# A change to a kernel

A Trainium2 kernel in raw Bass for eight cores. Each change is traced through the code before it is run; then its result is given, and at the end why.

## The inputs

From the reference program:

~~~python
D_MODEL = 1024
BATCH = 8
SEQ = 4096
DEPTH = 4
N_META = 16
N_MIXERS = 3
D_FF = 2816
NORMS_PER_LAYER = 6
RMS_EPS = 1e-6
CONV_WIDTH = 3
GLA_HEADS = 4
GLA_DK = D_MODEL // 2
GLA_DV = D_MODEL
GLA_HK = GLA_DK // GLA_HEADS
GLA_HV = GLA_DV // GLA_HEADS
GLA_RANK = 16
GLA_GATE_NORMALIZER = 16.0
GLA_CHUNK = 64
GLA_IN = 2 * GLA_DK + 2 * GLA_DV + GLA_RANK
SB_HEADS = 16
SB_HEAD_DIM = D_MODEL // SB_HEADS
SB_BLOCK = 128
N_A = (DEPTH + 2) // 3
N_B = (DEPTH + 1) // 3
N_C = DEPTH // 3
kernel_name = 'hybrid_conv_gla_stickbreaking_macaron'
def setup_inputs(seed: int = 0) -> dict:
    key = jax.random.key(seed)
    ks = jax.random.split(key, 16)
    f32 = jnp.float32
    nrm = lambda kk, shape, fan_in: jax.random.normal(kk, shape, f32) * (fan_in ** -0.5)
    return {
        'x': jax.random.normal(ks[0], (BATCH, SEQ, D_MODEL), f32),
        'meta_tokens': jax.random.normal(ks[1], (N_META, D_MODEL), f32),
        'norm_gains': 1.0 + 0.05 * jax.random.normal(ks[2], (DEPTH, NORMS_PER_LAYER, D_MODEL), f32),
        'ffn_w_in': nrm(ks[3], (DEPTH, 2, D_MODEL, 2 * D_FF), D_MODEL),
        'ffn_w_out': nrm(ks[4], (DEPTH, 2, D_FF, D_MODEL), D_FF),
        'conv_w_in': nrm(ks[5], (N_A, D_MODEL, 3 * D_MODEL), D_MODEL),
        'conv_w': nrm(ks[6], (N_A, CONV_WIDTH, D_MODEL), CONV_WIDTH),
        'conv_w_out': nrm(ks[7], (N_A, D_MODEL, D_MODEL), D_MODEL),
        'gla_w_in': nrm(ks[8], (N_B, D_MODEL, GLA_IN), D_MODEL),
        'gla_w_gate_up': nrm(ks[9], (N_B, GLA_RANK, GLA_DK), GLA_RANK),
        'gla_b_gate': 0.1 * jax.random.normal(ks[10], (N_B, GLA_DK), f32),
        'gla_norm': 1.0 + 0.05 * jax.random.normal(ks[11], (N_B, GLA_HV), f32),
        'gla_w_out': nrm(ks[12], (N_B, GLA_DV, D_MODEL), GLA_DV),
        'sb_w_in': nrm(ks[13], (N_C, D_MODEL, 3 * D_MODEL), D_MODEL),
        'sb_w_out': nrm(ks[14], (N_C, D_MODEL, D_MODEL), D_MODEL),
    }
~~~

## The kernel

This version passes the check below. Parts that the changes do not touch are left out, as marked.

~~~python
import bisect
import heapq
import numpy as np
import concourse.bass as bass
import concourse.mybir as mybir
from concourse.bass_utils import run_bass_kernel_spmd
F32 = mybir.dt.float32
BF16 = mybir.dt.bfloat16
ALU = mybir.AluOpType
AF = mybir.ActivationFunctionType
D = 1024
DFF = 2816
NMETA = 16
EPS = 1e-6
TAIL = 16
# ... lines 16 to 23 stand in the diff
    def __init__(self, name):
        self.name = name
        self.w = []
        self.rd = []
        self.prev = []
        self.sem = None
        self.ndma = 0
        self.lo = 0
# ... lines 32 to 38 stand in the diff
        self.ops = []
# ... lines 40 to 49 stand in the diff
        o.seq = len(self.ops)
        o.key = self.pos if self.key is None else self.key
        if self.key is None and eng in ("act", "dve", "pool"):
            o.key -= self.BONUS
        o.dur = dur
        o.lat = lat
# ... lines 56 to 61 stand in the diff
        for b in w:
            if b.w or b.rd:
                b.prev = b.w + b.rd
            deps.update(b.prev)
            b.w = [o]
            b.rd = []
        for b in wp:
            if b.rd:
                b.prev = b.w + b.rd
                b.w = []
                b.rd = []
            deps.update(b.prev)
            b.w.append(o)
        for b in r:
            b.rd.append(o)
        deps.discard(o)
        if after is not None:
            deps.add(after)
        o.deps = deps
# ... lines 81 to 86 stand in the diff
            if self.hook is not None:
                self.hook()
        return o
# ... lines 90 to 92 left out
    def alias(self, new, old):
        for b in new:
            prev = []
            for a in old:
                if a.lo < b.hi and b.lo < a.hi:
                    prev += a.w + a.rd if (a.w or a.rd) else a.prev
            b.w = []
            b.rd = []
            b.prev = list(dict.fromkeys(prev))
# ... lines 102 to 104 left out
    def schedule(self):
# ... lines 106 to 110 left out
        for o in ops:
            for d in o.deps:
                d.succ.append(o)
        fut = {e: [] for e in ENGS}
# ... lines 115 to 120 stand in the diff
        order = []
        n = len(ops)
        while len(order) < n:
# ... lines 124 to 138 left out
            _, s = heapq.heappop(av[e])
            o = ops[s]
            o.start = t
            if e == "sp":
                free[e] = t + o.dur
# ... lines 144 to 149 stand in the diff
            xl = self.XLAT[e]
# ... lines 151 to 162 left out
    def emit(self):
# ... lines 164 to 167 left out
        for e in ENGS[:4]:
            esem[e] = len(sems)
            sems.append(nc.alloc_semaphore("e_" + e))
        bufsem = {}
        for o in order:
            if o.eng == "sp" and o.buf.sem is None:
                o.buf.sem = len(sems)
                sems.append(nc.alloc_semaphore("d_%s_%d" % (o.buf.name, len(sems))))
        ns = len(sems)
        cnt = {e: 0 for e in ENGS}
        known = {e: np.zeros(ns, np.int64) for e in ENGS}
        waits = []
        for o in order:
# ... lines 181 to 183 left out
            for d in o.deps:
                if d.eng == "pe" and e == "pe":
                    continue
                s, v = (d.buf.sem, d.val) if d.eng == "sp" else (esem[d.eng], d.val)
# ... lines 188 to 193 left out
            for s, (v, d) in lst:
# ... lines 195 to 198 left out
                d.waited = True
                out.append((s, d))
            out.reverse()
            waits.append(out)
# ... lines 203 to 209 left out
        cnt = {e: 0 for e in ENGS}
        for o in order:
            if o.eng != "sp":
                if o.waited:
                    cnt[o.eng] += 1
                o.cnt = cnt[o.eng]
        E = {"pe": nc.tensor, "act": nc.scalar, "dve": nc.vector, "pool": nc.gpsimd, "sp": nc.sync}
        nw = 0
        for o, ws in zip(order, waits):
            eng = E[o.eng]
            tg = [(sems[s], d.val if d.eng == "sp" else d.cnt) for s, d in ws]
            nw += len(tg)
            for s, v in tg[:-1]:
                eng.wait_ge(s, v)
# ... lines 224 to 228 left out
            if o.eng == "sp":
                ins.then_inc(sems[o.buf.sem], 16)
            elif o.waited:
                ins.then_inc(sems[esem[o.eng]], 1)
        last = {}
        for o in order:
            if o.eng == "sp":
                last[o.buf.sem] = o.val
        for s, v in last.items():
            nc.sync.wait_ge(sems[s], v)
        print("built: ops=%d waits=%d sems=%d modelled us=%.1f busy=%s" % (
            len(order), nw, ns, self.makespan / 1000,
            {e: round(sum(o.dur for o in order if o.eng == e) / 1000) for e in ENGS}))
def build(L, phases=None, plan_only=False):
# ... lines 243 to 249 stand in the diff
    x_d = din("x", (L, D))
    meta_d = din("meta_tokens", (NMETA, D))
# ... lines 252 to 265 left out
    KINDS = []
# ... lines 267 to 271 left out
    def idram(name, shape, dt=BF16):
        return nc.dram_tensor(name, list(shape), dt, kind="Internal").ap()
# ... lines 274 to 276 left out
    for t in range(NT):
        T = Tile()
        T.t = t
        T.t0 = 512 * t
        T.n = 512 if t < NT - 1 else 528
        T.blocks = [(i, 128 * i, 128) for i in range(4)]
        T.splits = [(0, 512)]
        T.chains = [(T.t0, 256), (T.t0 + 256, 256)]
        if T.n > 512:
            T.blocks.append((4, 512, TAIL))
            T.splits = [(0, 256), (256, 272)]
# ... lines 288 to 294 stand in the diff
    cur = [base]
    span = {}
    def at(name, shape, dt, off=None):
        f = int(np.prod(shape[1:])) * mybir.dt.size(dt)
        f = (f + 31) // 32 * 32
        if off is None:
            off = cur[0]
            cur[0] += f
            assert cur[0] <= nc.sbuf_usable_end, (name, cur[0])
        t = nc.alloc_sbuf_tensor_at(name, list(shape), dt, offset=off)
        span[name] = (off, off + f)
        return t
    def bind(bufs, *names):
        for b in bufs:
            b.lo = min(span[n][0] for n in names)
            b.hi = max(span[n][1] for n in names)
    def full(t):
        return t[tuple(slice(None) for _ in t.shape)]
# ... lines 313 to 317 left out
    gcol = full(at("gcol", (128, 8, 32), F32))
# ... lines 319 to 325 left out
    hres = [full(at("hres%d" % i, (128, D), F32)) for i in range(2)]
    xn = [full(at("xn%d" % i, (128, D), BF16)) for i in range(2)]
    xnT = [full(at("xnT%d" % i, (128, 8, 528), BF16)) for i in range(2)]
    hid = full(at("hid", (128, 22, 528), BF16))
# ... lines 330 to 336 stand in the diff
        cur[0] = X0
# ... lines 338 to 358 left out
    wgu = full(at("wgu", (32, 512), BF16))
# ... lines 360 to 373 stand in the diff
    def bank(i):
        return pp[i // 2][:, (i % 2) * 512:(i % 2) * 512 + 512]
    cB = Buf("const")
    gcB = Buf("gcol")
# ... lines 378 to 381 left out
    hresB = [Buf("hres") for _ in range(2)]
    xnB = [Buf("xn") for _ in range(2)]
    xnTB = [[Buf("xnT") for _ in range(5)] for _ in range(2)]
    hidB = [[Buf("hid%d" % m), Buf("hid%d" % m)] for m in range(22)]
# ... lines 386 to 392 stand in the diff
    stgB = [Buf("stg%d" % i) for i in range(2)]
    hid2B = [[Buf("hid2_%d" % m), Buf("hid2_%d" % m)] for m in range(22)]
    cvoB = [Buf("cvo%d" % i) for i in range(2)]
    convBufs = stgB + cvoB + [x for y in hid2B for x in y]
    wguB, aB, m01B, kdTB, sgmB, ogB = Buf("wgu"), Buf("a"), Buf("m01"), Buf("kdT"), Buf("sgm"), Buf("og")
    SstB = [Buf("Sst") for _ in range(4)]
    SbfB = [[Buf("Sbf") for _ in range(4)] for _ in range(2)]
# ... lines 400 to 422 stand in the diff
    def rot(name, n):
        i = rr.get(name, -1) + 1
        rr[name] = i
        return i % n
    def pe(mms, r, w):
        calls = []
        dur = 0.0
        for kind, a, b, c, st, sp in mms:
            N = int(np.prod(a.shape[1:]))
            if kind == "T":
                calls.append(("transpose", dict(out=a, in_=b, identity=c)))
                dur += 90.0
            else:
                calls.append(("matmul", dict(out=a, lhsT=b, rhs=c, start=st, stop=sp, skip_group_check=True)))
                dur += max(N / 2.4 + 3.0, 90.0)
        return g.op("pe", calls, r=r, w=w, dur=dur, lat=60.0)
    def nfree(ap):
        return int(np.prod(ap.shape[1:]))
    def act(out, in_, func, r, w, wp=(), bias=None, scale=None, accum=None):
        kw = dict(out=out, in_=in_, func=func)
        ex = 0.0
        if bias is not None:
            kw["bias"] = bias
            if not isinstance(bias, float):
                ex = 93.0
        if scale is not None:
            kw["scale"] = scale
        if accum is not None:
            kw["accum_out"] = accum
        if accum is not None:
            ex += 190.0
        return g.op("act", [("activation", kw)], r=r, w=w, wp=wp, dur=nfree(in_) / 1.2 + 60 + ex, lat=130.0)
# ... lines 455 to 464 stand in the diff
        return g.op("sp", [("dma_start", dict(out=out, in_=in_))], r=r, w=w, wp=wp, dur=350.0, nbytes=nb, buf=buf, after=after)
# ... lines 466 to 470 left out
    def bank2():
        if ps["p"] % 2:
            ps["p"] += 1
        i = ps["p"] % ps["n"]
        ps["p"] += 2
        return pp[i // 2][:, :], [bankB[i], bankB[i + 1]]
# ... lines 477 to 485 left out
        kind, l, j = KINDS[p]
# ... lines 487 to 496 left out
        w.gi = gi
# ... lines 498 to 505 left out
        if kind in ("gla", "sb"):
# ... lines 507 to 520 left out
    def scale_op(eng, out, in_, gain, r, w=(), wp=()):
# ... lines 522 to 532 left out
        else:
# ... lines 534 to 540 stand in the diff
        own = dst is None
# ... lines 542 to 606 left out
    def h_load(p, T, b, off, nb, dst, dB, after=None):
        ps_, rb = h_src(p, T, b, off, nb)
        for src, a, z in ps_:
# ... lines 610 to 613 left out
        l2, l2B = col()
        act(l2[0:nb], l1[0:nb], AF.Exp, [l1B], [l2B], scale=-0.5)
        return l2, l2B
    def pre_stats(p, T, b, off, nb, spare=False):
        i = rot("hin", 2)
        if spare and rot("spare", 4) > 1:
            hin, hinB = tmp, tmpB
# ... lines 621 to 633 stand in the diff
                scalar1=rs[0:nb], scalar2=None, op0=ALU.mult)
        return k
    def pre_T(slot, b, off, nb, k, on_pe=False):
        if on_pe:
            pb, pB = bank1()
# ... lines 639 to 649 left out
        p, T, slot = job.p, job.T, job.slot
# ... lines 651 to 669 left out
    def post(p, T, b, off, nb, py, pyB, gr, grB, after=None):
# ... lines 671 to 675 left out
        ss, ssB = col()
        act(tmp[k].bitcast(BF16)[0:nb, 0:D], py[0:nb, :], AF.Square, pyB, [tmpB[k], ssB], accum=ss[0:nb])
# ... lines 678 to 684 stand in the diff
            dma(h_d[gb, 0:nb, :], hres[i][0:nb, :], hresB[i], r=[hresB[i]], w=[hB[gb]])
# ... lines 686 to 689 left out
    def hb(m, off, n, hB_=None):
        hB_ = hidB if hB_ is None else hB_
        r = []
        if off < 256:
            r.append(hB_[m][0])
        if off + n > 256:
            r.append(hB_[m][1])
        return r
    def parts_of(job):
        if job.part == "O":
# ... lines 700 to 705 stand in the diff
            quad, bl = bl[:4], bl[4:]
# ... lines 707 to 714 left out
        for T, hd, hdB, b, off, nb in bl:
# ... lines 716 to 732 left out
    def mm8(dst, dB, wap, wB, xs, xB, m=128):
        for q in range(2):
            pe([("M", dst, wap[:, k, 0:m], xs(k), k == 0, k == 7) for k in range(4 * q, 4 * q + 4)], r=[wB] + xB, w=[dB])
    def xB_of(job, c0, n, slot=None):
        bl = (job.T if slot in (None, job.slot) else job.T2).blocks
        return [xnTB[job.slot if slot is None else slot][b] for b, off, nb in bl if off < c0 + n and off + nb > c0]
    def ffn_body(job):
# ... lines 740 to 745 stand in the diff
            if not first:
                return ring_load(w, i)
            if i not in pend:
                a = rot("ring", 8)
                b = rot("ring", 8)
                assert b == a + 1
                u = i // 2
                convert(p, ("in", ffn_in_d[KINDS[p][1], KINDS[p][2]], u), ("dve", "pool", "act"), (ring[:, a:a + 2, :], [ringB[a], ringB[b]]))
                for q, z in ((2 * u, a), (2 * u + 1, b)):
                    pend[q] = (ring[:, z, :].rearrange("p (k n) -> p k n", k=8), ringB[z])
            return pend.pop(i)
# ... lines 757 to 799 left out
        yield from out_proj(job, 22, wl)
# ... lines 801 to 806 stand in the diff
            pool("memset", [], haloB[hi], n=16, ap=halo[:, hi, :, :], constant=0.0)
        wl = []
        for fc in range(8):
            ws = [ring_load(w, part * 8 + fc) for part in (1, 2, 0)]
            wl.append(res_load(w.cout, w.coutB, fc))
            for c0, n in T.splits:
# ... lines 813 to 825 left out
                uB = uxB[ui]
                acopy(cs, pc, [pcB], [csB])
                pool("tensor_copy", [haloB[hi][fc]], [], [uB], n=2, out=u[:, 0:2], in_=halo[:, hi, fc, :])
                dve("tensor_tensor", [csB, phB], [], [uB], n=n, out=u[:, 2:2 + n], in0=ph, in1=cs, op=ALU.mult)
# ... lines 830 to 836 stand in the diff
                yield
        for _ in out_proj(job, 8, wl):
# ... lines 839 to 865 left out
    def gla_body(job):
        p, T, s = job.p, job.T, job.slot
# ... lines 868 to 875 left out
        for c0, n in T.splits:
# ... lines 877 to 880 left out
        for which, v in ((0, qv), (1, kv_)):
# ... lines 882 to 892 left out
        def front(b, off, nb):
# ... lines 894 to 899 left out
            E = sg[k][0:nb, 0:512]
# ... lines 901 to 988 left out
        if T.t == NT - 1:
# ... lines 990 to 1009 stand in the diff
            for c in range(8):
                wc, wcB = ring_load(w, 8 * which + c)
                hc = 8 * which + c
                for c0, n in T.splits:
                    pb, pB = bank1()
                    xs = lambda k: xnT[s][:, k, c0:c0 + n]
                    mm8(pb[:, 0:n], pB, wc, wcB, xs, xB_of(job, c0, n))
# ... lines 1017 to 1052 stand in the diff
        wl = []
# ... lines 1054 to 1056 left out
        yield from out_proj(job, 8, wl)
    def attention(T, k0, k1):
# ... lines 1059 to 1145 stand in the diff
                    yield
# ... lines 1147 to 1155 left out
    def job(p, t, part=None):
        jb = Job()
        jb.p, jb.T, jb.part, jb.T2, jb.slot = p, tiles[t], part, None, 0
        kind = KINDS[p][0]
# ... lines 1160 to 1176 stand in the diff
    seq = []
    SB = next((p for p in phases if KINDS[p][0] == "sb"), None)
# ... lines 1179 to 1181 left out
    else:
        i = phases.index(SB)
        zp = phases[i - 1] if i > 0 else None
        for p in phases[:max(i - 1, 0)]:
            seq += [job(p, t) for t in range(NT)]
        after = phases[i + 1:]
        st2 = []
# ... lines 1189 to 1199 stand in the diff
            waited = 0.0
# ... lines 1201 to 1205 left out
            while len(st2) < total:
# ... lines 1207 to 1239 left out
                elif k == "O":
                    jb = job(SB, t, "O")
                    if pos < a1[t]:
                        waited += a1[t] - pos
                        pos = a1[t]
                    jb.aend = pos
# ... lines 1246 to 1252 stand in the diff
                    bdone[t] = pos
# ... lines 1254 to 1257 left out
            return waited, st2
        rho = max(lin - tail - head, 0.3 * lin) / sum(wts)
        if PL['rho']:
            rho *= PL['rho']
        for _ in range(1 if PL['rho'] else 60):
            waited, st2 = plan(rho)
            if waited < 20e3:
# ... lines 1265 to 1267 left out
        build.rho = rho
        seq += st2
        pos = 0.0
        bend, obeg = [0.0] * NT, [0.0] * NT
# ... lines 1272 to 1278 stand in the diff
        e = 0.0
# ... lines 1280 to 1302 left out
    for ap, val, pat, cm, cmp in ((Ub, 1.0, [[-1, 128]], 1, ALU.is_ge), (Vb, 1.0, [[1, 128]], -1, ALU.is_gt), (Mincl, -1.0 / 16, [[1, 128]], -1, ALU.is_ge)):
# ... lines 1304 to 1311 left out
        pb, pB = bank1()
# ... lines 1313 to 1322 left out
    for i, jb in enumerate(seq):
# ... lines 1324 to 1333 left out
    for i, _ in enumerate(pre_gen(seq[0])):
        if i == 1:
            g.key = g.pos + 1.0
    g.key = None
# ... lines 1338 to 1352 left out
    for i, jb in enumerate(seq):
# ... lines 1354 to 1359 left out
            need_units(LAST)
# ... lines 1361 to 1367 stand in the diff
            finish_attention(jb.T.t)
# ... lines 1369 to 1378 left out
        for _ in jb.body(jb):
# ... lines 1380 to 1400 left out
def kernel(**inputs):
    x = np.ascontiguousarray(inputs["x"], dtype=np.float32)
    B, L, _ = x.shape
    key = (L, 12)
    if key not in _CACHE:
# ... lines 1406 to 1415 left out
~~~

## The check

Each version is built for the chip and then run in the instruction-level simulator with its race detector on. The run must end, and the outputs must be finite and agree with the reference within bounds. A version can fail by a data race, a semaphore race, a deadlock, NaN or inf, wrong values, a read of memory that it has not written, or a refusal by the build. The simulator fills memory that was never written with NaN and refuses most reads of bytes that still belong to an earlier tile. The race detector takes semaphore waits and drains, with what follows from them, as order. Queue order serves between TensorE's matmuls and transposes, except in the row-tile case below; on another engine it does not order a compute instruction's write after an earlier compute instruction's read, whatever the distance. It also counts as data races, when nothing orders them, two engines on one PSUM bank and 32-partition quadrant, reads included; two matmuls from different row tiles of one tiling mode into one bank and quadrant; and two Pool instructions in which different Q7 cores both read or both write the same 16 partitions, the cores being counted from each operand's start partition. A wait on an engine's compute instruction covers its earlier compute instructions. Most reads of SBUF or PSUM bytes last written under another tensor's name are refused, padding included.

## Change 1, to the kernel above

~~~diff
--- before.py
+++ after.py
@@ -16,8 +16,13 @@
 GLA_ORDER = "TMFO"
 LATE = (5000.0, 6000.0, 9000.0)
 AEND = 16e3
+RATE = dict(ffn=1.0, out22=1.0, out8=1.0, conv=1.0, sb=1.0)
+LPOOL = True
+GPS = True
+SCRATCH = 32
+XNACT = True
 AHEAD = 25e3
-PL = dict(z=400e3, b=250e3, o=15e3, c=20e3, thru=0, hold=0, rho=0.92)
+PL = dict(z=400e3, b=250e3, o=15e3, c=20e3, thru=0, hold=1, rho=0.96)
 ENGS = ("pe", "act", "dve", "pool", "sp")
 class Buf:
     __slots__ = ("name", "w", "rd", "prev", "sem", "ndma", "lo", "hi")
@@ -32,7 +37,7 @@
         self.hi = 1 << 30
 class Op:
     __slots__ = ("eng", "calls", "deps", "key", "seq", "dur", "lat", "nbytes", "buf", "val", "succ", "ndep",
-                 "ready", "start", "fin", "idx", "snap", "cnt", "waited")
+                 "ready", "start", "fin", "idx", "snap", "cnt", "waited", "port")
 class Graph:
     def __init__(self, nc):
         self.nc = nc
@@ -40,10 +45,12 @@
         self.pos = 0.0
         self.key = None
         self.lastpe = None
+        self.wpos = 0.0
+        self.rate = 1.0
         self.mainpos = []
         self.mainpe = []
         self.hook = None
-    def op(self, eng, calls, r=(), w=(), wp=(), dur=100.0, lat=60.0, nbytes=0, buf=None, after=None):
+    def op(self, eng, calls, r=(), w=(), wp=(), dur=100.0, lat=60.0, nbytes=0, buf=None, after=None, port=False):
         o = Op()
         o.eng = eng
         o.calls = calls
@@ -56,6 +63,7 @@
         o.nbytes = nbytes
         o.buf = buf
         o.waited = False
+        o.port = port
         deps = set()
         for b in r:
             deps.update(b.w)
@@ -81,6 +89,7 @@
         self.ops.append(o)
         if eng == "pe" and self.key is None:
             self.pos += dur
+            self.wpos += dur * self.rate
             self.lastpe = o
             self.mainpos.append(self.pos)
             self.mainpe.append(o)
@@ -115,6 +124,7 @@
         av = {e: [] for e in ENGS}
         free = {e: 0.0 for e in ENGS}
         dmafree = 0.0
+        portfree = 0.0
         for o in ops:
             if o.ndep == 0:
                 heapq.heappush(fut[o.eng], (0.0, o.key, o.seq))
@@ -144,6 +154,10 @@
                 dmafree = max(dmafree, t + o.dur) + o.nbytes / 300.0
                 o.fin = dmafree + 1900.0
             else:
+                if o.port:
+                    t = max(t, portfree)
+                    portfree = t + o.dur
+                    o.start = t
                 free[e] = t + o.dur
                 o.fin = t + o.dur + o.lat
             order.append(o)
@@ -243,7 +257,7 @@
     NP = L + NMETA
     NT = L // 512
     assert L % 512 == 0
-    nc = bass.Bass("TRN2", target_bir_lowering=False)
+    nc = bass.Bass("TRN2", target_bir_lowering=False, dynamic_dma_scratch_size=SCRATCH)
     g = Graph(nc)
     def din(name, shape):
         return nc.dram_tensor(name, list(shape), F32, kind="ExternalInput").ap()
@@ -288,7 +302,6 @@
             T.chains = [(T.t0, 176), (T.t0 + 176, 176), (T.t0 + 352, 176)]
         tiles.append(T)
     NB = 4 * NT + 1
-    NKB = 2 * NT + 1
     h_d = idram("h_scr", [NB, 128, D], F32)
     hB = [Buf("h%d" % i) for i in range(NB)]
     base = (nc.sbuf_base + 63) // 64 * 64
@@ -330,7 +343,6 @@
     sg = [full(at("sg%d" % i, (128, 528), F32)) for i in range(4)]
     ux = [full(at("ux%d" % i, (128, 530), F32)) for i in range(2)]
     tmp = [full(at("tmp%d" % i, (128, D), F32)) for i in range(2)]
-    junk = [full(at("junk", (128, D), BF16))]
     X0 = cur[0]
     XEND = nc.sbuf_usable_end
     def region():
@@ -360,14 +372,14 @@
     a_aug = full(at("a_aug", (32, 528), BF16))
     m01 = full(at("m01", (128, 4, 128), BF16))
     region()
-    NE = 3
+    NE, NTT, NG, NKV = 6, 4, 1, 5
     ee = [full(at("ee%d" % i, (128, 1024), F32)) for i in range(NE)]
-    tt = [full(at("tt%d" % i, (128, 512), F32)) for i in range(2)]
+    tt = [full(at("tt%d" % i, (128, 512), F32)) for i in range(NTT)]
     La = [full(at("La%d" % i, (128, 512), BF16)) for i in range(2)]
-    Ga = [full(at("Ga%d" % i, (128, 512), F32)) for i in range(2)]
-    wa = [full(at("wa%d" % i, (128, 1024), BF16)) for i in range(2)]
-    NKV = 5
-    kv = [full(at("kv%d" % i, (128, 3, 2, 256), BF16)) for i in range(NKV)]
+    Ga = [full(at("Ga%d" % i, (128, 512), F32)) for i in range(NG)]
+    NW = 3
+    wa = [full(at("wa%d" % i, (128, 1024), BF16)) for i in range(NW)]
+    kv = [full(at("kv%d" % i, (128, 3, 512), BF16)) for i in range(NKV)]
     qa = [full(at("qa%d" % i, (128, 256), BF16)) for i in range(2)]
     oT = full(at("oT", (128, 8, 528), BF16))
     pp = [nc.alloc_psum_tensor("pp%d" % i, [128, 1024], F32) for i in range(4)]
@@ -386,7 +398,6 @@
     sgB = [Buf("sg") for _ in range(4)]
     uxB = [Buf("ux") for _ in range(2)]
     tmpB = [Buf("tmp") for _ in range(2)]
-    junkB = [Buf("junk")]
     haloB = [[Buf("halo") for _ in range(8)] for _ in range(2)]
     sttB = [Buf("st") for _ in range(64)]
     bankB = [Buf("bank%d" % i) for i in range(8)]
@@ -400,23 +411,25 @@
     LgB, eqB, qgB, kgB, kdB, vsbB, sgtB, attTB, ogTB = [[Buf("gl") for _ in range(2)] for _ in range(9)]
     glaBufs = [wguB, aB, m01B, kdTB, sgmB, ogB] + SstB + SbfB[0] + SbfB[1] + LgB + eqB + qgB + kgB + kdB + vsbB + sgtB + attTB + ogTB
     eeB = [Buf("ee") for _ in range(NE)]
-    ttB, LaB, GaB, waB, qaB = [[Buf("at") for _ in range(2)] for _ in range(5)]
+    LaB, qaB = [[Buf("at") for _ in range(2)] for _ in range(2)]
+    waB = [Buf("wa") for _ in range(NW)]
+    ttB = [Buf("tt") for _ in range(NTT)]
+    GaB = [Buf("Ga") for _ in range(NG)]
     oTB = [Buf("oT") for _ in range(8)]
     kvB = [Buf("kv") for _ in range(NKV)]
     for i in range(2):
         bind([stgB[i]], "stg%d" % i)
         bind([cvoB[i]], "cvo%d" % i)
         for nm, bs in (("Lg", LgB), ("eq", eqB), ("qg", qgB), ("kg", kgB), ("kd", kdB), ("vsb", vsbB), ("sgt", sgtB), ("attT", attTB), ("ogT", ogTB),
-                       ("tt", ttB), ("La", LaB), ("Ga", GaB), ("wa", waB), ("qa", qaB)):
+                       ("La", LaB), ("qa", qaB)):
             bind([bs[i]], nm + str(i))
         bind(SbfB[i], "Sbf%d" % i)
     bind([x for y in hid2B for x in y], "hid2")
     for nm, bs in (("wgu", [wguB]), ("a_aug", [aB]), ("m01", [m01B]), ("kdT", [kdTB]), ("sgm", [sgmB]), ("og", [ogB]), ("Sst", SstB)):
         bind(bs, nm)
-    for i in range(NE):
-        bind([eeB[i]], "ee%d" % i)
-    for i in range(NKV):
-        bind([kvB[i]], "kv%d" % i)
+    for nm, bs in (("ee", eeB), ("tt", ttB), ("Ga", GaB), ("kv", kvB), ("wa", waB)):
+        for i, x in enumerate(bs):
+            bind([x], nm + str(i))
     bind(oTB, "oT")
     attBufs = eeB + ttB + LaB + GaB + waB + qaB + oTB + kvB
     rr = {}
@@ -455,10 +468,16 @@
     def acopy(out, in_, r, w, wp=(), mul=None):
         c = ("copy", dict(out=out, in_=in_)) if mul is None else ("mul", dict(out=out, in_=in_, mul=mul))
         return g.op("act", [c], r=r, w=w, wp=wp, dur=nfree(in_) / 1.2 + 60, lat=180.0)
-    def dve(m, r, w, wp=(), n=512, fast=1, extra=0.0, **kw):
-        return g.op("dve", [(m, kw)], r=r, w=w, wp=wp, dur=(n / fast + 110) / 0.96 + extra, lat=40.0)
-    def pool(m, r, w, wp=(), n=512, rate=2.9, extra=0.0, **kw):
-        return g.op("pool", [(m, kw)], r=r, w=w, wp=wp, dur=n * rate + 100 + extra, lat=70.0)
+    def in_sbuf(ap):
+        return not ap.tensor.name.startswith("pp")
+    def dve(m, r, w, wp=(), n=512, fast=1, **kw):
+        src = [kw[k] for k in ("in_", "in0", "in1") if k in kw]
+        two = all(in_sbuf(a) for a in src) and (len(src) == 2 or (m != "memset" and in_sbuf(kw["out"])))
+        if m == "tensor_scalar" and two:
+            fast = 2
+        return g.op("dve", [(m, kw)], r=r, w=w, wp=wp, dur=(n / fast + 75) / 0.96, lat=80.0, port=two)
+    def pool(m, r, w, wp=(), n=512, rate=2.2, extra=0.0, **kw):
+        return g.op("pool", [(m, kw)], r=r, w=w, wp=wp, dur=n * rate + 110 + extra, lat=70.0, port=True)
     def dma(out, in_, buf, r=(), w=(), wp=(), after=None):
         nb = int(np.prod(in_.shape)) * mybir.dt.size(in_.dtype)
         nb = max(nb, int(np.prod(out.shape)) * mybir.dt.size(out.dtype))
@@ -534,7 +553,7 @@
             if gain is None:
                 pool("tensor_copy", r, w, wp, n=n, rate=1.0, out=out, in_=in_)
             else:
-                pool("tensor_scalar", r, w, wp, n=n, rate=1.0, extra=130.0, out=out, in0=in_, scalar1=gain, scalar2=1.0, op0=ALU.mult, op1=ALU.mult)
+                pool("tensor_scalar", r, w, wp, n=n, rate=1.0, out=out, in0=in_, scalar1=gain, scalar2=1.0, op0=ALU.mult, op1=ALU.mult)
     def convert(p, u, engs, dst=None):
         w = weights[p]
         s = rot("stg", 2)
@@ -621,13 +640,14 @@
         else:
             hin, hinB = hin_, hin_B
         h_load(p, T, b, off, nb, hin[i], hinB[i])
-        j = rot("junk", 1)
+        k = rot("xn", 2)
         ss, ssB = col()
-        act(junk[j][0:nb, :], hin[i][0:nb, :], AF.Square, [hinB[i]], [junkB[j], ssB], accum=ss[0:nb])
+        act(xn[k][0:nb, :], hin[i][0:nb, :], AF.Square, [hinB[i]], [xnB[k], ssB], accum=ss[0:nb])
         rs, rsB = rstd_of(ss, ssB, nb, 1.0 / D, 0)
-        k = rot("xn", 2)
-        if nb == 128:
-            pool("tensor_scalar", [hinB[i], rsB], [xnB[k]], n=1024, rate=1.0, extra=130.0, out=xn[k], in0=hin[i],
+        if XNACT:
+            act(xn[k][0:nb, :], hin[i][0:nb, :], AF.Copy, [hinB[i], rsB], [xnB[k]], scale=rs[0:nb])
+        elif nb == 128:
+            pool("tensor_scalar", [hinB[i], rsB], [xnB[k]], n=1024, rate=1.0, out=xn[k], in0=hin[i],
                  scalar1=rs, scalar2=1.0, op0=ALU.mult, op1=ALU.mult)
         else:
             dve("tensor_scalar", [hinB[i], rsB], [xnB[k]], n=1024, out=xn[k][0:nb, :], in0=hin[i][0:nb, :],
@@ -678,7 +698,7 @@
         rs, rsB = rstd_of(ss, ssB, nb, (4.0 if hf else 1.0) / D, 1 if hf else 0)
         dve("scalar_tensor_tensor", pyB + [rsB, grB], [tmpB[k]], n=1024, out=tmp[k][0:nb, :], in0=py[0:nb, :], scalar=rs[0:nb],
             in1=gr[0:nb, :], op0=ALU.mult, op1=ALU.mult)
-        (pool if nb == 128 else dve)("tensor_tensor", [tmpB[k], hresB[i]], [hresB[i]], n=1024, **({"rate": 2.4} if nb == 128 else {}), out=hres[i][0:nb, :],
+        (pool if nb == 128 else dve)("tensor_tensor", [tmpB[k], hresB[i]], [hresB[i]], n=1024, out=hres[i][0:nb, :],
                                      in0=hres[i][0:nb, :], in1=tmp[k][0:nb, :], op=ALU.add)
         gb = 4 * T.t + b
         if p != LAST:
@@ -700,6 +720,7 @@
             return [(job.T, 0, oT, [[x, x] for x in oTB])]
         return [(job.T, job.slot, hid, hidB)] + ([(job.T2, 1 - job.slot, hid2, hid2B)] if job.T2 is not None else [])
     def out_proj(job, K, wl, hooks=True):
+        g.rate = RATE["out%d" % K]
         gr, grB = get_grow(job.p)
         bl = [(T, hd, hdB) + bl for T, _, hd, hdB in parts_of(job) for bl in T.blocks]
         if job is seq[0] and K == 22 and ps["n"] == 8:
@@ -740,6 +761,7 @@
         p, T, s = job.p, job.T, job.slot
         w = weights[p]
         first = p == phases[0] and T.t == 0
+        g.rate = RATE["ffn"]
         pend = {}
         wl = []
         def get(i):
@@ -801,6 +823,7 @@
     def conv_body(job):
         p, T, s = job.p, job.T, job.slot
         w = weights[p]
+        g.rate = RATE["conv"]
         ci = 24 + 3 * (KINDS[p][1] // 3)
         hi = KINDS[p][1] // 3
         if T.t == 0:
@@ -830,7 +853,7 @@
                 pool("tensor_copy", [uB], [haloB[hi][fc]], n=2, out=halo[:, hi, fc, :], in_=u[:, n:n + 2])
                 dve("tensor_scalar", [uB, gcB], [acB], n=n, out=ac, in0=u[:, 0:n], scalar1=gcol[:, fc, ci:ci + 1], scalar2=None, op0=ALU.mult)
                 for tap in (1, 2):
-                    dve("scalar_tensor_tensor", [uB, gcB, acB], [acB], n=n, extra=190.0, out=ac, in0=u[:, tap:tap + n], scalar=gcol[:, fc, ci + tap:ci + tap + 1],
+                    dve("scalar_tensor_tensor", [uB, gcB, acB], [acB], n=n, out=ac, in0=u[:, tap:tap + n], scalar=gcol[:, fc, ci + tap:ci + tap + 1],
                         in1=ac, op0=ALU.mult, op1=ALU.add)
                 dve("tensor_tensor", [acB, pbB], hb(fc, c0, n), n=n, out=hid[:, fc, c0:c0 + n], in0=pbb, in1=ac, op=ALU.mult)
             if fc in (1, 3, 5, 6):
@@ -990,20 +1013,19 @@
             g.alias(convBufs, glaBufs)
     sbx = {}
     def sb_setup():
-        sbx["K"] = idram("sb_k", [8, 128, NKB, 256])
-        sbx["V"] = idram("sb_v", [8, 128, NKB, 2, 128])
+        sbx["K"] = idram("sb_k", [8, NT + 1, 128, 512])
+        sbx["V"] = idram("sb_v", [8, NT + 1, 256, 256])
         sbx["Q"] = idram("sb_q", [8, 128, NP])
         for nm in "KQV":
             sbx[nm + "B"] = [[Buf("sb" + nm) for _ in range(NT)] for _ in range(8)]
-        g.alias(attBufs, convBufs)
+        g.alias(attBufs, convBufs + glaBufs)
         for i in range(NKV):
-            dve("memset", [], [], [kvB[i]], n=512, ap=kv[i][64:128, 0, :, :], constant=0.0)
-            dve("memset", [], [], [kvB[i]], n=512, ap=kv[i][0:64, 1, :, :], constant=0.0)
-    def kbs_of(T):
-        return [(2 * T.t + i, 256 * i, 128) for i in range(2)] + ([(2 * NT, 512, TAIL // 2)] if T.n > 512 else [])
+            dve("memset", [], [], [kvB[i]], n=512, ap=kv[i][64:128, 0, :], constant=0.0)
+            dve("memset", [], [], [kvB[i]], n=512, ap=kv[i][0:64, 1, :], constant=0.0)
     def sbq_body(job):
         p, T, s = job.p, job.T, job.slot
         w = weights[p]
+        g.rate = RATE["sb"]
         if T.t == 0:
             sb_setup()
         for which in range(2):
@@ -1017,36 +1039,41 @@
                     if which == 0:
                         acopy(hid[:, hc, c0:c0 + n], pb[:, 0:n], [pB], hb(hc, c0, n), mul=0.125)
                     else:
-                        for kb, o, npr in kbs_of(T):
-                            if not (c0 <= o < c0 + n):
-                                continue
-                            sv = pb[:, o - c0:o - c0 + 2 * npr].rearrange("p (r a) -> p a r", a=2)
-                            dv = hid[:, hc, o:o + 2 * npr].rearrange("p (a r) -> p a r", a=2)
-                            dve("tensor_copy", [pB], [], hb(hc, o, 2 * npr), n=2 * npr, out=dv, in_=sv)
+                        nq = min(n, 512 - c0)
+                        sv = pb[:, 0:nq].rearrange("p (k a) -> p a k", a=2)
+                        dv = hid[:, hc, 0:512].rearrange("p (a k) -> p a k", a=2)[:, :, c0 // 2:(c0 + nq) // 2]
+                        dve("tensor_copy", [pB], [], hidB[hc], n=nq, out=dv, in_=sv)
+                        if nq < n:
+                            sv = pb[:, nq:n].rearrange("p (k a) -> p a k", a=2)
+                            dv = hid[:, hc, 512:512 + TAIL].rearrange("p (a k) -> p a k", a=2)
+                            dve("tensor_copy", [pB], [], hidB[hc], n=TAIL, out=dv, in_=sv)
                 if which == 0:
                     dma(sbx["Q"][c, :, T.t0:T.t0 + T.n], hid[:, hc, 0:T.n], hidB[hc][0], r=hidB[hc], w=[sbx["QB"][c][T.t]])
                 else:
-                    for kb, o, npr in kbs_of(T):
-                        dma(sbx["K"][c, :, kb, 0:2 * npr], hid[:, hc, o:o + 2 * npr], hidB[hc][0], r=hidB[hc], wp=[sbx["KB"][c][T.t]])
+                    dma(sbx["K"][c, T.t], hid[:, hc, 0:512], hidB[hc][0], r=hidB[hc], wp=[sbx["KB"][c][T.t]])
+                    if T.n > 512:
+                        dma(sbx["K"][c, NT, :, 0:TAIL], hid[:, hc, 512:512 + TAIL], hidB[hc][0], r=hidB[hc], wp=[sbx["KB"][c][T.t]])
                 if c in (2, 6):
                     yield
         wv = [res_load(w.crow["v"], w.crow["vB"], k) for k in range(8)]
-        for kb, o, npr in kbs_of(T):
-            for par in range(2):
-                pv, pvB = bank2()
-                xB = xB_of(job, o, 2 * npr)
-                for q in range(4):
-                    pe([("M", pv[0:npr, 512 * c:512 * c + 512], xnT[s][:, kk, o + par:o + par + 2 * npr - 1:2], wv[kk][0][:, 512 * c:512 * c + 512],
-                         kk == 0, kk == 7) for kk in (2 * q, 2 * q + 1) for c in range(2)], r=xB + [wv[2 * q][1], wv[2 * q + 1][1]], w=pvB)
-                m = 16 + 2 * rot("vst", 3)
-                vv = hid[:, m:m + 2, :].rearrange("p c n -> p (c n)")[0:npr, 0:1024]
-                vB = hidB[m] + hidB[m + 1]
-                if par:
-                    acopy(vv, pv[0:npr, :], pvB, vB)
-                else:
-                    dve("tensor_copy", pvB, vB, n=1024, out=vv, in_=pv[0:npr, :])
-                dma(sbx["V"][:, 0:npr, kb, par, :].rearrange("h p f -> p h f"), vv.rearrange("p (h f) -> p h f", h=8), hidB[m][0], r=vB,
-                    wp=[sbx["VB"][h][T.t] for h in range(8)])
+        V4 = sbx["V"].rearrange("h b (p s) c -> h b p (s c)", s=2)
+        vblk = [(V4[:, T.t, :, 128 * q:128 * q + 128], q, 4, 128) for q in range(4)]
+        if T.n > 512:
+            vblk += [(sbx["V"][:, NT, 0:TAIL // 2, 128 * q:128 * q + 128], 512 + q, 2, TAIL // 2) for q in range(2)]
+        for dst, o, sp_, npr in vblk:
+            pv, pvB = bank2()
+            xB = xB_of(job, o // 4 * 4, sp_ * npr)
+            for q in range(4):
+                pe([("M", pv[0:npr, 512 * c:512 * c + 512], xnT[s][:, kk, o:o + sp_ * (npr - 1) + 1:sp_], wv[kk][0][:, 512 * c:512 * c + 512],
+                     kk == 0, kk == 7) for kk in (2 * q, 2 * q + 1) for c in range(2)], r=xB + [wv[2 * q][1], wv[2 * q + 1][1]], w=pvB)
+            m = 16 + 2 * rot("vst", 3)
+            vv = hid[:, m:m + 2, :].rearrange("p c n -> p (c n)")[0:npr, 0:1024]
+            vB = hidB[m] + hidB[m + 1]
+            if o % 2:
+                acopy(vv, pv[0:npr, :], pvB, vB)
+            else:
+                dve("tensor_copy", pvB, vB, n=1024, out=vv, in_=pv[0:npr, :])
+            dma(dst.rearrange("h p f -> p h f"), vv.rearrange("p (h f) -> p h f", h=8), hidB[m][0], r=vB, wp=[sbx["VB"][h][T.t] for h in range(8)])
     def sbo_body(job):
         p, T = job.p, job.T
         w = weights[p]
@@ -1059,87 +1086,124 @@
         items = []
         for q0, n in T.chains:
             kmax = (q0 + n - 1) // 256
+            un = []
+            if kmax == 2 * NT:
+                un.append(("t", NT))
+                kmax -= 1
+            if kmax % 2 == 0:
+                un.append(("p", kmax // 2))
+                kmax -= 1
+            un += [("q", b) for b in range(kmax // 2, -1, -1)]
             for hp in range(8):
-                for kb in range(kmax, -1, -1):
-                    items.append((q0, n, hp, kb, kmax))
-        N = len(items)
+                for u in un:
+                    items.append((q0, n, hp, u, u is un[0], u is un[-1]))
+        N = sum(2 if it[3][0] == "q" else 1 for it in items)
         yield from ()
-        z2 = pp[2][:, :].rearrange("p (b c) -> p b c", b=2)
-        zB = [bankB[4], bankB[5]]
+        Z, ZB = bank(4), bankB[4]
+        G, GB = bank(5), bankB[5]
         S, SB = bank(6), bankB[6]
         AV, AVB = bank(7), bankB[7]
-        st = {}
-        for i, (q0, n, hp, kb, kmax) in enumerate(items):
-            key = k0 + (k1 - k0) * i / N
-            while g.pos < key and not sbx.get("flush"):
+        i = 0
+        def sub(kap, npr, n, qi, vi, base, cm, lout):
+            ei = rot("ee", NE)
+            e4 = ee[ei][0:npr, 0:4 * n].rearrange("p (h a n) -> p h a n", h=2, a=2)
+            for wh in range(2):
+                pe([("M", Z[0:npr, a * n:a * n + n], kap(wh, a), qa[qi][:, 0:n], True, True) for a in range(2)], r=[kvB[vi], qaB[qi]], w=[ZB])
+                act(ee[ei][0:npr, 2 * n * wh:2 * n * wh + 2 * n], Z[0:npr, 0:2 * n], AF.Exp, [ZB], [], [eeB[ei]])
+            if base is not None:
+                ef = ee[ei][:, 0:4 * n].rearrange("p (h a n) -> p h a n", h=2, a=2)
+                pool("affine_select", [eeB[ei]], [eeB[ei]], n=4 * n, rate=1.0, out=ef, in_=ef, pattern=[[0, 2], [-1, 2], [1, n]],
+                     compare_op=ALU.is_ge, fill=0.0, base=base, channel_multiplier=cm)
+            dve("scalar_tensor_tensor", [eeB[ei]], [eeB[ei]], n=2 * n, out=e4[:, :, 1, :], in0=e4[:, :, 0, :], scalar=1.0, in1=e4[:, :, 1, :],
+                op0=ALU.add, op1=ALU.mult)
+            ti = rot("tt", NTT)
+            t2 = tt[ti][0:npr, 0:2 * n]
+            pool("tensor_tensor", [eeB[ei]], [ttB[ti]], n=2 * n, out=t2.rearrange("p (h n) -> p h n", h=2), in0=e4[:, :, 0, :], in1=e4[:, :, 1, :], op=ALU.add)
+            if lout is None:
+                act(t2, t2, AF.Ln, [ttB[ti]], [ttB[ti]], bias=1.0)
+            else:
+                act(La[lout][0:npr, 0:2 * n], t2, AF.Ln, [ttB[ti]], [LaB[lout]], bias=1.0)
+            return ei, e4, t2, ttB[ti]
+        for q0, n, hp, (kind, qb), first, last in items:
+            def at_(j):
+                return kpos + 4500.0 * j
+            while g.wpos < k0 + (k1 - k0) * i / N and not sbx.get("flush"):
                 yield
-            g.key = key
-            first, last = kb == kmax, kb == 0
-            npr = 128 if kb < 2 * NT else TAIL // 2
+            kpos = g.pos
+            g.key = kpos
+            npr = TAIL // 2 if kind == "t" else 128
             if first:
                 qi = rot("qa", 2)
                 dma(qa[qi][:, 0:n], sbx["Q"][hp, :, q0:q0 + n], qaB[qi], r=[sbx["QB"][hp][T.t]], w=[qaB[qi]])
-            if first or kb % 2 == 1:
-                b0 = kb // 2 * 2
-                nk = kb - b0 + 1
-                vi = rot("kv", NKV)
-                ts = sorted(set(min(k // 2, NT - 1) for k in range(b0, kb + 1)))
-                kr = [sbx["KB"][hp][t] for t in ts]
-                vr = [sbx["VB"][hp][t] for t in ts]
-                for a, z, wh in ((0, 64, 0), (64, 128, 1)):
-                    if kb == 2 * NT:
-                        if nk > 1:
-                            dma(kv[vi][a:z, wh, 0:nk - 1, :], sbx["K"][hp, a:z, b0:kb, :], kvB[vi], r=kr, wp=[kvB[vi]])
-                        dma(kv[vi][a:z, wh, nk - 1, 0:TAIL], sbx["K"][hp, a:z, kb, 0:TAIL], kvB[vi], r=kr, wp=[kvB[vi]])
-                    else:
-                        dma(kv[vi][a:z, wh, 0:nk, :], sbx["K"][hp, a:z, b0:kb + 1, :], kvB[vi], r=kr, wp=[kvB[vi]])
-                if kb == 2 * NT:
-                    if nk > 1:
-                        dma(kv[vi][:, 2, 0:nk - 1, :], sbx["V"][hp, :, b0:kb].rearrange("p k a f -> p k (a f)"), kvB[vi], r=vr, wp=[kvB[vi]])
-                    dma(kv[vi][0:npr, 2, nk - 1, :], sbx["V"][hp, 0:npr, kb].rearrange("p a f -> p (a f)"), kvB[vi], r=vr, wp=[kvB[vi]])
+            vi = rot("kv", NKV)
+            kr, vr = [sbx["KB"][hp][min(qb, NT - 1)]], [sbx["VB"][hp][min(qb, NT - 1)]]
+            K2, Vt = kv[vi][:, 0:2, :], kv[vi][:, 2, :]
+            if kind == "t":
+                for wh in range(2):
+                    dma(K2[64 * wh:64 * wh + 64, wh, 0:TAIL], sbx["K"][hp, qb, 64 * wh:64 * wh + 64, 0:TAIL], kvB[vi], r=kr, wp=[kvB[vi]])
+                dma(Vt[0:npr, 0:256], sbx["V"][hp, qb, 0:npr, :], kvB[vi], r=vr, wp=[kvB[vi]])
+            else:
+                for wh in range(2):
+                    dma(K2[64 * wh:64 * wh + 64, wh, :], sbx["K"][hp, qb, 64 * wh:64 * wh + 64, :], kvB[vi], r=kr, wp=[kvB[vi]])
+                if kind == "p":
+                    dma(Vt[:, 0:256], sbx["V"][hp, qb, 0:128, :], kvB[vi], r=vr, wp=[kvB[vi]])
                 else:
-                    dma(kv[vi][:, 2, 0:nk, :], sbx["V"][hp, :, b0:kb + 1].rearrange("p k a f -> p k (a f)"), kvB[vi], r=vr, wp=[kvB[vi]])
-            kl = kb - b0
-            K = kv[vi]
-            if kb == 2 * NT:
-                ksl = lambda wh, par: K[:, wh, kl, par * (TAIL // 2):(par + 1) * (TAIL // 2)]
-            else:
-                ksl = lambda wh, par: K[:, wh, kl, 128 * par:128 * par + 128]
-            pe([("M", z2[0:npr, wh, par * n:par * n + n], ksl(wh, par), qa[qi][:, 0:n], True, True) for wh in range(2) for par in range(2)],
-               r=[kvB[vi], qaB[qi]], w=zB)
-            ei = rot("ee", NE)
-            e4 = ee[ei][0:npr, 0:4 * n].rearrange("p (h a n) -> p h a n", h=2, a=2)
-            act(ee[ei][0:npr, 0:4 * n].rearrange("p (b c) -> p b c", b=2), z2[0:npr, :, 0:2 * n], AF.Exp, zB, [eeB[ei]])
-            if 256 * kb + 2 * npr - 1 >= q0:
-                ef = ee[ei][:, 0:4 * n].rearrange("p (h a n) -> p h a n", h=2, a=2)
-                pool("affine_select", [eeB[ei]], [eeB[ei]], n=4 * n, rate=1.0, out=ef, in_=ef, pattern=[[0, 2], [-1, 2], [1, n]],
-                     compare_op=ALU.is_ge, fill=0.0, base=q0 - 256 * kb - 1, channel_multiplier=-2)
-            dve("scalar_tensor_tensor", [eeB[ei]], [eeB[ei]], n=2 * n, extra=110.0, out=e4[:, :, 1, :], in0=e4[:, :, 0, :], scalar=1.0, in1=e4[:, :, 1, :],
-                op0=ALU.add, op1=ALU.mult)
-            ti = rot("tt", 2)
-            t2 = tt[ti][0:npr, 0:2 * n]
-            pool("tensor_tensor", [eeB[ei]], [ttB[ti]], n=2 * n, out=t2.rearrange("p (h n) -> p h n", h=2), in0=e4[:, :, 0, :], in1=e4[:, :, 1, :], op=ALU.add)
+                    dma(Vt, sbx["V"][hp, qb].rearrange("(p s) c -> p (s c)", s=2), kvB[vi], r=vr, wp=[kvB[vi]])
+            subs = []
             li = rot("La", 2)
             l2 = La[li][0:npr, 0:2 * n]
-            act(l2, t2, AF.Ln, [ttB[ti]], [LaB[li]], bias=1.0)
+            if kind == "q":
+                for sb in range(2):
+                    g.key = at_(sb)
+                    subs.append(sub(lambda wh, a: K2[:, wh, 256 * a + sb:256 * a + 256:2], npr, n, qi, vi,
+                                    q0 - 512 * qb - 1 - 2 * sb if 512 * qb + 511 >= q0 else None, -4, None))
+                (pool if LPOOL else dve)("tensor_tensor", [subs[0][3], subs[1][3]], [LaB[li]], n=2 * n, out=l2, in0=subs[0][2], in1=subs[1][2], op=ALU.add)
+            else:
+                if kind == "t":
+                    kap = lambda wh, a: K2[:, wh, a * npr:a * npr + npr]
+                else:
+                    kap = lambda wh, a: K2[:, wh, 256 * a:256 * a + 128]
+                kb = 2 * NT if kind == "t" else 2 * qb
+                subs.append(sub(kap, npr, n, qi, vi, q0 - 256 * kb - 1 if 256 * kb + 2 * npr - 1 >= q0 else None, -2, li))
+            key = at_(len(subs) - 1)
             g.key = key + LATE[0]
             pe([("M", S[:, 0:2 * n], Ub[0:npr, :], l2, first, True)], r=[LaB[li], cB], w=[SB])
             g.key = key
-            gi = rot("Ga", 2)
-            g2 = Ga[gi][0:npr, 0:2 * n]
-            act(g2, S[0:npr, 0:2 * n], AF.Exp, [SB], [GaB[gi]], scale=-1.0)
+            gs = []
+            def wa_step(sb, sub_, g2, gB):
+                ei, e4 = sub_[0:2]
+                wi = rot("wa", NW)
+                w4 = wa[wi][0:npr, 0:4 * n].rearrange("p (a h n) -> p a h n", a=2, h=2)
+                gb_ = g2.rearrange("p (h n) -> p h n", h=2).unsqueeze(1).broadcast_to([npr, 2, 2, n])
+                dve("tensor_tensor", [eeB[ei], gB], [waB[wi]], n=4 * n, out=w4, in0=e4.rearrange("p h a n -> p a h n"), in1=gb_, op=ALU.mult)
+                g.key = key + LATE[2]
+                pe([("M", AV[:, 0:2 * n], Vt[0:npr, 128 * (2 * sb + a):128 * (2 * sb + a) + 128], wa[wi][0:npr, 2 * n * a:2 * n * a + 2 * n],
+                     first and sb == 0 and a == 0, last and sb == len(subs) - 1 and a == 1) for a in range(2)], r=[kvB[vi], waB[wi]], w=[AVB])
+                g.key = key
+            for sb in range(len(subs)):
+                if sb == 0:
+                    g2, gB = G[0:npr, 0:2 * n], GB
+                    act(g2, S[0:npr, 0:2 * n], AF.Exp, [SB], [gB], scale=-1.0)
+                else:
+                    gi = rot("Ga", NG)
+                    g2, gB = Ga[gi][0:npr, 0:2 * n], GaB[gi]
+                    dve("tensor_tensor", [SB, subs[0][3], gs[0][1]], [gB], n=2 * n, out=g2, in0=S[0:npr, 0:2 * n], in1=subs[0][2], op=ALU.subtract)
+                    if GPS:
+                        act(G[0:npr, 0:2 * n], g2, AF.Exp, [gB], [GB], scale=-1.0)
+                        g2, gB = G[0:npr, 0:2 * n], GB
+                    else:
+                        act(g2, g2, AF.Exp, [gB], [gB], scale=-1.0)
+                gs.append((g2, gB))
+                if sb == 0 and GPS:
+                    wa_step(sb, subs[0], g2, gB)
             if not last:
                 g.key = key + LATE[1]
                 pe([("M", S[:, 0:2 * n], Vb[0:npr, :], l2, False, True)], r=[LaB[li], cB], w=[SB])
                 g.key = key
-            wi = rot("wa", 2)
-            w4 = wa[wi][0:npr, 0:4 * n].rearrange("p (a h n) -> p a h n", a=2, h=2)
-            gb_ = g2.rearrange("p (h n) -> p h n", h=2).unsqueeze(1).broadcast_to([npr, 2, 2, n])
-            dve("tensor_tensor", [eeB[ei], GaB[gi]], [waB[wi]], n=4 * n, extra=270.0, out=w4, in0=e4.rearrange("p h a n -> p a h n"), in1=gb_, op=ALU.mult)
-            g.key = key + LATE[2]
-            pe([("M", AV[:, 0:2 * n], K[0:npr, 2, kl, 128 * par:128 * par + 128], wa[wi][0:npr, 2 * n * par:2 * n * par + 2 * n],
-                 first and par == 0, last and par == 1) for par in range(2)], r=[kvB[vi], waB[wi]], w=[AVB])
-            g.key = key
+            for sb in range(len(subs)):
+                if sb or not GPS:
+                    wa_step(sb, subs[sb], *gs[sb])
+            i += len(subs)
             if last:
                 g.key = None
                 while T.t > 0 and not sbx.get(("o", T.t - 1)):
@@ -1160,17 +1224,20 @@
         T = tiles[t]
         f = sum(mmc(n) for _, n in T.splits)
         o = len(T.blocks) * 2 * mmc(512)
-        tr = 0.0
+        R = RATE
         if kind == "ffn":
-            jb.est, jb.body = 352 * f + 22 * o + tr, ffn_body
+            jb.est, jb.wst, jb.body = 352 * f + 22 * o, R["ffn"] * 352 * f + R["out22"] * 22 * o, ffn_body
         elif kind == "conv":
-            jb.est, jb.body = 192 * f + 8 * o + tr, conv_body
+            jb.est, jb.wst, jb.body = 192 * f + 8 * o, R["conv"] * 192 * f + R["out8"] * 8 * o, conv_body
         elif kind == "gla":
-            jb.est, jb.body = 72 * f + 24 * o + tr + len(T.blocks) * 5000, gla_body
+            jb.est, jb.body = 72 * f + 24 * o + len(T.blocks) * 5000, gla_body
+            jb.wst = jb.est
         elif part == "B":
-            jb.est, jb.body = 128 * f + 8 * o + tr, sbq_body
+            jb.est, jb.body = 128 * f + 8 * o, sbq_body
+            jb.wst = R["sb"] * jb.est
         else:
             jb.est, jb.body = 8 * o, sbo_body
+            jb.wst = R["out8"] * jb.est
         jb.pre = part != "O"
         jb.name = (p, t, part)
         return jb
@@ -1189,11 +1256,11 @@
         wts = [8 * sum(((q0 + n - 1) // 256 + 1) * (n + 40) for q0, n in T.chains) for T in tiles]
         lin = 0.0
         for t in range(NT):
-            lin += (job(zp, t).est if zp is not None else 0) + job(SB, t, "B").est + job(SB, t, "O").est + sum(job(p, t).est for p in after)
+            lin += (job(zp, t).wst if zp is not None else 0) + job(SB, t, "B").wst + job(SB, t, "O").wst + sum(job(p, t).wst for p in after)
         tail = 0.0
         for t in range(max(0, NT - 2), NT):
-            tail += job(SB, t, "O").est + sum(job(p, t).est for p in after)
-        head = (job(zp, 0).est if zp is not None else 0) + job(SB, 0, "B").est
+            tail += job(SB, t, "O").wst + sum(job(p, t).wst for p in after)
+        head = (job(zp, 0).wst if zp is not None else 0) + job(SB, 0, "B").wst
         def plan(rho):
             st2 = []
             pos = 0.0
@@ -1246,7 +1313,7 @@
                 else:
                     jb = job(after[prog[t]], t)
                     prog[t] += 1
-                pos += jb.est
+                pos += jb.wst
                 if k == "Z":
                     zdone[t] = pos
                 elif k == "B":
@@ -1272,7 +1339,7 @@
         for jb in st2:
             if jb.part == "O":
                 obeg[jb.T.t] = pos
-            pos += jb.est
+            pos += jb.wst
             if jb.part == "B":
                 bend[jb.T.t] = pos
         att_win = []
@@ -1361,7 +1428,7 @@
         else:
             need_units(jb.p)
         if jb is sbfirst:
-            sbx["pos0"] = g.pos
+            sbx["pos0"] = g.wpos
             ps["n"] = 4
             ps["p"] = (ps["p"] + 3) // 4 * 4
         if jb.part == "O":
~~~

### Trace

1. Hunks, in order.
- Constants: `RATE` (all 1.0), `LPOOL`, `GPS`, `SCRATCH`, `XNACT`, `PL` with hold=1 and rho=0.96.
- `Op.port`, `wpos`, `rate`, `portfree`: model state.
- `bass.Bass(..., dynamic_dma_scratch_size=32)`.
- `NKB` and `junk` are removed.
- Attention region: ee 6, tt 4, Ga 1, wa 3, kv reshaped to (3, 512); Bufs and binds follow.
- `dve`/`pool` cost helpers lose or change arguments.
- `pre_stats`: Square goes to xn, then a scaled Copy on ACT.
- `post`, `out_proj`, ffn and conv: costs only.
- `sb_setup`, `sbq_body`: new K and V DRAM layouts, wider alias.
- `attention`: units q/p/t, bank 4 for Z, bank 5 for G, `sub`, `wa_step`.
- `wst` replaces `est` in planning.

2. Space. The attention region before was ee 12288 + tt 4096 + La 2048 + Ga 4096 + wa 4096 + kv 15360 + qa 1024 + oT 8448 = 51456 bytes. After: 24576 + 8192 + 2048 + 2048 + 6144 + 15360 + 1024 + 8448 = 67840. Growth is 16384. `junk` returns 2048. The Trainium skill's SBUF page puts the descriptor scratch at 16 KiB per partition; at 32 bytes it returns about 16352. Together 18400 covers 16384. All DMAs from `dma()` go on "sp", so the Pool rings are not needed by them. That the builder takes 32 is not shown.

3. Model state. `portfree` can only raise `t` before `free`, `fin` and `start` are set. The order still comes from a forward pass over ready operations, and semaphores are derived from it, so no cycle arises. With every rate 1.0, `wpos` equals `pos`, and both `pos0` and the test `g.wpos < k0 + ...` use it. The effect of hold=1 lies in omitted lines.

4. Helpers. Could `dve` receive a stray `extra`? The three printed users lose it; omitted calls cannot be checked. For memset, `src` is empty, `len(src) == 2` is false and `m != "memset"` is false, so `kw["out"]` is not touched.

5. `pre_stats`. `act(xn[k]..., AF.Square, ..., [xnB[k], ssB])`, then `act(xn[k][0:nb, :], hin..., AF.Copy, [hinB[i], rsB], [xnB[k]], scale=rs[0:nb])`. The second write depends on the first through `b.prev = b.w + b.rd`. The first waits for the old readers of that slot. A per-partition scale is a legal ACTIVATE operand. For the tail nb=16, both write 16 rows.

6. K staging. Position a·256+k must hold key 2k+a. n=512: `sv` is (k a)->a k, all columns. Last tile, c0=0, n=256: dv columns 0:128. c0=256, n=272: nq=256, dv columns 128:256, and `pb[:, 256:272]` goes to 512:528 as a·8+k. Both splits use wp on both halves of hidB[hc]; the first finds readers from the last use and moves them to `prev`, and the second adds the same deps. The DMA reads `r=hidB[hc]`, hence both writers.

7. V staging. Block q takes tokens q, q+4, ..., q+508. The slice for q=3 ends at 3+508+1=512. Destination V4[p, 128q] holds token 4p+q. Tail: o=513 gives 513+14+1=528, 8 rows, token 512+2p+q. `xB_of(job, 0, 512)` names blocks 0-3, and (512, 16) names block 4.
Seen as 256 rows, row r=2p+s holds tokens 4p+2s and 4p+2s+1, that is 2r and 2r+1. Kind p reads rows 0:128, which gives keys 2p+a as required.

8. Units, NT=8.
- t=0, chain (0,256): kmax=0, p0, then range(-1,-1,-1), empty.
- t=0, chain (256,256): kmax=1, q0.
- t=3, first chain: kmax=6, p3, q2..q0.
- t=7: (3584,176) gives 14, p7, q6..q0; (3760,176) gives 15, q7..; (3936,176) ends at 4111, kmax=16, t, then q7...
All keys are covered once, latest first. `N` counts two for q, and `i += len(subs)` matches.

9. Masks. In q, lhsT `K2[:, wh, 256 * a + sb:256 * a + 256:2]` has 128 columns, key 4p+2sb+a. The select value is q0+x-512qb-1-2sb-a-4p, at least 0 exactly when key<query. In p and t, cm=-2 matches key 2p+a. Does the t select read unwritten rows? `ef` covers 128 rows while Exp writes 8. It is met only at t=7, after tiles 0-6 rotated all six ee slots with 1024 columns and 128 rows, under the same name. Closed by that rotation.

10. Arithmetic. Sub totals are L=ln((1+e0)(1+e1)). `l2` is L0+L1 in bf16, and Ub includes group p. Sub 0 needs exp(-S): given. Sub 1 holds later keys and must exclude L0: `in0=S..., in1=subs[0][2], op=ALU.subtract`. That is right; the bf16 rounding stays in the exponent and is of the kind the single pair had. Vb then completes the sum for the next unit. AV slices 128·(2sb+a) match V's token 4p+2sb+a. AV starts once, at `first and sb == 0 and a == 0`.

11. PSUM. Z: two matmuls fill at most 512 columns of bank 4, each closed, so the second start destroys no partial sum. ACT's read of `[ZB]` precedes the next PE write through w=[ZB]. The two Exps write disjoint ee halves as wp; the select or DVE op reading eeB depends on both.
S in bank 6 is read by ACT (Exp) and by DVE (subtract). The PSUM page counts two readers of one bank and quadrant as a collision. The DVE op lists `gs[0][1]`, which is GB, in its reads; GB.w is that very Exp, so it waits for its completion. The Vb matmul has w=[SB] and waits for both readers. The next Exp of S waits for the PE write.
G in bank 5: Exp writes, `wa_step(0)` reads on DVE, then the second Exp has w=[GB] and waits for that read. It reads Ga from SBUF. `wa_step(1)` reads the new G. The next unit's Exp waits in turn. Each DVE op has one PSUM input.

12. SBUF reuse. tt slot 0 is read by the Pool add and by the subtract; both stand in rd before rotation reaches it. Ga has one slot, whose next writer waits for the ACT read. wa's three slots carry Bufs that the AV matmuls read. Pool operands start at partition 0, so Q7 cores keep their own 16 partitions. The Pool add has SBUF operands only.

13. kv. The memsets zero rows 64:128 of wh 0 and 0:64 of wh 1, all 512 columns; the DMAs fill only the other halves, so zeros persist. For t, 16 columns are loaded and kap reads a·8..a·8+8. Vt is read only where loaded. The alias now lists `convBufs + glaBufs`, so larger attention tensors overlapping only GLA bytes are ordered too.

14. Weighing. No printed line produces a fault. The riskiest new access is the DVE read of S beside ACT's read of the same bank; `[SB, subs[0][3], gs[0][1]]` closes it. Residual risk sits in omitted planning and evacuation lines, the 32-byte scratch and a leftover keyword. The forecast is a pass.

Verdict before the run: it passes the check (chance of passing: 84 in 100).

### Result

The version passed the check. It also gave the right result on a Trainium2 chip.

## Why change 1 passed

A near version failed with a data race:

~~~text
RaceCondition: Single-core race (core 0)
WRITE(m01_104) without proper synchronization with prior op WRITE(kv2_123) which is DVE instruction #2, but this WRITE is only synchronized with DVE instructions through #0.
Prior Instruction I-136 : DVE Memset out=[dt.bfloat16@kv2_123_set+98304:[[1536, 64], [1, 512]]] mode=Const constant=0 
Current Instruction I-152 :  PL Memset out=[dt.bfloat16@m01_104_set:[[512, 128], [1, 512]]] mode=Const constant=16256  update:S[e_pool]++1
~~~

From that version to this one:

~~~diff
--- before.py
+++ after.py
@@ -23,5 +23,5 @@
 XNACT = True
 AHEAD = 25e3
-PL = dict(z=400e3, b=250e3, o=15e3, c=20e3, thru=0, hold=0, rho=None)
+PL = dict(z=400e3, b=250e3, o=15e3, c=20e3, thru=0, hold=1, rho=0.96)
 ENGS = ("pe", "act", "dve", "pool", "sp")
 class Buf:
@@ -1019,5 +1019,5 @@
         for nm in "KQV":
             sbx[nm + "B"] = [[Buf("sb" + nm) for _ in range(NT)] for _ in range(8)]
-        g.alias(attBufs, convBufs)
+        g.alias(attBufs, convBufs + glaBufs)
         for i in range(NKV):
             dve("memset", [], [], [kvB[i]], n=512, ap=kv[i][64:128, 0, :], constant=0.0)
@@ -1188,5 +1188,5 @@
                     gi = rot("Ga", NG)
                     g2, gB = Ga[gi][0:npr, 0:2 * n], GaB[gi]
-                    dve("tensor_tensor", [SB, subs[0][3]], [gB], n=2 * n, out=g2, in0=S[0:npr, 0:2 * n], in1=subs[0][2], op=ALU.subtract)
+                    dve("tensor_tensor", [SB, subs[0][3], gs[0][1]], [gB], n=2 * n, out=g2, in0=S[0:npr, 0:2 * n], in1=subs[0][2], op=ALU.subtract)
                     if GPS:
                         act(G[0:npr, 0:2 * n], g2, AF.Exp, [gB], [GB], scale=-1.0)
~~~

The place most easily broken is the shared SBUF region laid out from `X0`, where conv, GLA and attention tensors overlap under different names and only `g.alias` orders them. This change doubles `ee`, `tt` and enlarges `wa`, so `kv2` moves from byte 32768 to byte 49152 of the region. The `kv` memsets in `sb_setup` pass no reads and no other dependency, so their order rests wholly on `prev`, which `alias` fills only from the listed old buffers whose span overlaps.

The near version had `g.alias(attBufs, convBufs)`. Its message names the result: I-136, the DVE memset of `kv2`, was emitted before I-152, the Pool memset of `m01`, over common bytes, with no wait between them. `kv2` evidently took no dependency from `m01`'s users, so the scheduler was free to hoist the memset to the start. The passing line `g.alias(attBufs, convBufs + glaBufs)` makes each attention buffer wait for the writers and readers of any GLA tensor under it.

The old kernel had the conv-only call too. Its smaller layout likely kept the `kv` buffers within spans of `convBufs`, which inherit GLA users through `g.alias(convBufs, glaBufs)`; the conv and GLA layout is partly left out. The overlap rule is in the code; the race and its pair come from the message.

The trace in hindsight. Step 13 decided it: it says the alias lists `convBufs + glaBufs`, so tensors "overlapping only GLA bytes are ordered too". It did not work out that `kv2` had moved or that its memset has no other dependency. The byte sums, slices, chains and key maps recount as written. Steps 2, 3, 4 and 14 leaned on unseen matters: the 32-byte scratch, planning lines and omitted `dve` calls. The result settles that the build takes the scratch size and that no leftover keyword stops it. The chip run gave the right result as well.

To carry over. When tensors grow or move inside a region reused under other names, recompute which old tensors each new one overlaps and check that the alias list names them all, above all for a first write such as a memset that has no other dependency.
